# A change to a kernel

A Trainium2 kernel in Tile for eight cores. Each change is traced through the code before it is run; then its result is given, and at the end why.

## The inputs

From the reference program:

~~~python
D_MODEL = 1024
BATCH = 1
SEQ = 1024
DEPTH = 1
CTX_LEN = 256
GRID_W = 64
HEAD_DIM = 64
GQA_HEADS = 8
GQA_KV_HEADS = 2
GQA_GROUP = GQA_HEADS // GQA_KV_HEADS
DIFF_HEADS = 4
DIFF_V_DIM = 2 * HEAD_DIM
MIX_WIDTH = GQA_HEADS * HEAD_DIM + DIFF_HEADS * DIFF_V_DIM
A_Q_COLS = GQA_HEADS * HEAD_DIM
A_KV_COLS = GQA_KV_HEADS * HEAD_DIM
B_QK_COLS = DIFF_HEADS * 2 * HEAD_DIM
B_V_COLS = DIFF_HEADS * DIFF_V_DIM
QKV_COLS = A_Q_COLS + 2 * A_KV_COLS + 2 * B_QK_COLS + B_V_COLS
Q_BLOCK = 128
ROPE_THETA = 10000.0
N_EXPERTS = 32
TOP_K = 4
D_FF = D_MODEL
SWIGLU_ALPHA = 1.702
SWIGLU_LIMIT = 7.0
EXPERT_BLOCK = 128
N_MOD = 6
EPS = 1e-6
kernel_name = 'hybrid_gqa_diffattn_moe_dit_layer'
_drawn_inputs = setup_float32
def setup_float32(seed: int = 0) -> dict:
    key = jax.random.key(0)
    ks = jax.random.split(key, 21)
    f32 = jnp.float32
    nrm = lambda k, shape, s: jax.random.normal(k, shape, f32) * s
    return {
        'x': nrm(ks[0], (BATCH, SEQ, D_MODEL), 1.0),
        'c': nrm(ks[1], (BATCH, D_MODEL), 1.0),
        'ctx': nrm(ks[2], (BATCH, CTX_LEN, D_MODEL), 1.0),
        'c_ctx': nrm(ks[3], (D_MODEL,), 1.0),
        'w_ada': nrm(ks[4], (DEPTH, D_MODEL, N_MOD * D_MODEL), 0.5 * D_MODEL ** -0.5),
        'b_ada': nrm(ks[5], (DEPTH, N_MOD * D_MODEL), 0.02),
        'g_attn': 1.0 + nrm(ks[6], (DEPTH, D_MODEL), 0.05),
        'w_qkv': nrm(ks[7], (DEPTH, D_MODEL, QKV_COLS), D_MODEL ** -0.5),
        'gqa_q_norm': 1.0 + nrm(ks[8], (DEPTH, HEAD_DIM), 0.05),
        'gqa_k_norm': 1.0 + nrm(ks[9], (DEPTH, HEAD_DIM), 0.05),
        'diff_lambda': nrm(ks[10], (DEPTH, 4, HEAD_DIM), 0.1),
        'diff_subln': 1.0 + nrm(ks[11], (DEPTH, DIFF_V_DIM), 0.05),
        'w_o': nrm(ks[12], (DEPTH, MIX_WIDTH, D_MODEL), MIX_WIDTH ** -0.5),
        'g_ffn': 1.0 + nrm(ks[13], (DEPTH, D_MODEL), 0.05),
        'w_router': nrm(ks[14], (DEPTH, D_MODEL, N_EXPERTS), D_MODEL ** -0.5),
        'b_router': nrm(ks[15], (DEPTH, N_EXPERTS), 0.01),
        'w_in': nrm(ks[16], (DEPTH, N_EXPERTS, D_MODEL, 2 * D_FF), D_MODEL ** -0.5),
        'b_in': nrm(ks[17], (DEPTH, N_EXPERTS, 2 * D_FF), 0.02),
        'w_out': nrm(ks[18], (DEPTH, N_EXPERTS, D_FF, D_MODEL), D_FF ** -0.5),
        'b_out': nrm(ks[19], (DEPTH, N_EXPERTS, D_MODEL), 0.02),
        'g_final': 1.0 + nrm(ks[20], (D_MODEL,), 0.05),
    }
def setup_float32(seed=0):
    import zlib
    import numpy as np
    out = dict(_drawn_inputs(seed))
    spreads = {}
    factors = {'g_attn': 5.981,
     'gqa_q_norm': 8.0,
     'gqa_k_norm': 8.0,
     'diff_lambda': 3.655,
     'diff_subln': 3.831,
     'b_router': 21.079,
     'b_in': 23.407,
     'b_out': 29.661,
     'g_ffn': 3.292}
    for name, (base, spread) in spreads.items():
        noise = np.random.default_rng([zlib.crc32(name.encode()), seed]).standard_normal(out[name].shape)
        drawn = base * np.exp(spread * noise) if base else spread * noise
        out[name] = __import__('jax').numpy.asarray(drawn.astype(out[name].dtype))
    for name, factor in factors.items():
        out[name] = (out[name] * factor).astype(out[name].dtype)
    return out
def setup_inputs():
    return {k: jnp.asarray(v).astype(jnp.bfloat16) for k, v in setup_float32(0).items()}
~~~

## The kernel

This version passes the check below. Parts that the changes do not touch are left out, as marked.

~~~python
import math
import numpy as np
import concourse.bass as bass
from concourse import mybir
F32 = mybir.dt.float32
BF = mybir.dt.bfloat16
FR = mybir.dt.float32r
F16 = mybir.dt.float16
U32 = mybir.dt.uint32
ALU = mybir.AluOpType
AF = mybir.ActivationFunctionType
AX = mybir.AxisListType
GROUPS = [list(range(8))]
EPS = 1e-6
CAP = 192
BLKS = [(0, 128), (128, 64)]
def input_shard_spec():
    ex = ("core_a", "core_b", "hbm")
    return {
        "w_in": (None, ex, None, None),
        "b_in": (None, ex, None),
        "w_out": (None, ex, None, None),
        "b_out": (None, ex, None),
    }
def _tables():
    rows = 1024 // 64
    row = np.repeat(np.arange(rows, dtype=np.float32), 64)
    col = np.tile(np.arange(64, dtype=np.float32), rows)
    inv = 10000.0 ** (-np.arange(16, dtype=np.float32) / 16)
    ang = np.stack([row[:, None] * inv, col[:, None] * inv], axis=1).astype(np.float32)
    cos, sin = np.cos(ang), np.sin(ang)
    c = np.stack([cos, cos], axis=2).reshape(1024, 64)
    s = np.stack([-sin, sin], axis=2).reshape(1024, 64)
    f = lambda a: a.reshape(8, 128, 64).transpose(1, 0, 2).reshape(128, 512)
    return np.concatenate([f(c), f(s)], axis=1).astype(np.float32)
def _consts():
    p = np.arange(128, dtype=np.float32)[:, None]
    return np.concatenate(
        [
            np.eye(128, dtype=np.float32),
            np.tile(np.arange(1, CAP + 1, dtype=np.float32)[None, :], (128, 1)),
            p + 1,
# ... lines 43 to 48 stand in the diff
def kernel(tc, ins, outs):
    nc = tc.nc
    V, A, P, T, S = nc.vector, nc.scalar, nc.gpsimd, nc.tensor, nc.sync
    out = outs[0]
    x_in, ctx_in = ins["x"][0], ins["ctx"][0]
    w_ada, b_ada, w_qkv = ins["w_ada"][0], ins["b_ada"][0], ins["w_qkv"][0]
    w_in, w_out = ins["w_in"][0], ins["w_out"][0]
# ... lines 56 to 66 stand in the diff
        def at(name, shape, dt, off):
            return ar.tile(shape, dt, name=name, tag=name, offset=off)
# ... lines 69 to 111 stand in the diff
            A.dma_start(
                out=x_sb[:, 2 + 2 * i : 4 + 2 * i, :],
                in_=x_in[256 * i : 256 * i + 256, :].rearrange("(t p) d -> p t d", p=128),
            )
        S.dma_start(out=gq[:, 0, :], in_=ins["gqa_q_norm"][0].partition_broadcast(128))
        S.dma_start(out=gq[:, 1, :], in_=ins["gqa_k_norm"][0].partition_broadcast(128))
        tabs = at("tabs", [128, 2, 8, 64], F32, 139776)
        S.dma_start(out=tabs[:], in_=tab[:, :].rearrange("p (a t f) -> p a t f", a=2, t=8))
        S.dma_start(out=wa2[:], in_=w_ada[:, bass.ds(pid * 512 + 2048, 512)].rearrange("(k p) c -> p k c", p=128))
        cst = sm.tile([128, NCST - 128], F32, name="cst")
        S.dma_start(out=cst[:], in_=cst_d[:, 128:NCST])
        dl = sm.tile([128, 4, 64], BF, name="dl")
        S.dma_start(out=dl[:], in_=ins["diff_lambda"][0].partition_broadcast(128))
        subg = sm.tile([128, 128], BF, name="subg")
        S.dma_start(out=subg[:], in_=ins["diff_subln"][0].partition_broadcast(128))
        brt = sm.tile([128, 32], BF, name="brt")
        S.dma_start(out=brt[:], in_=ins["b_router"][0].partition_broadcast(128))
        wrt = sm.tile([128, 8, 32], BF, name="wrt")
        S.dma_start(out=wrt[:], in_=ins["w_router"][0].rearrange("(k p) c -> p k c", p=128))
        idf = idf[:]
        iota1 = cst[:, 0:CAP]
# ... lines 133 to 142 stand in the diff
        P.memset(half[:], -0.5)
        zt = sm.tile([128, 1024], BF, name="zt")
        P.memset(zt[:], 0.0)
# ... lines 146 to 162 stand in the diff
        mods = sm.tile([128, 8, 5], F32, name="mods")
        m2r = sm.tile([4, 128], F32, name="m2r")
# ... lines 165 to 181 stand in the diff
                sc4[:, :, 2:4].rearrange("p k v -> p v k"), sf[:], sc4[:, :, 0:2].rearrange("p k v -> p v k"), ALU.subtract
            )
            mp = pp.tile([128, 2, 4], F32, name="mp", tag="mm")
# ... lines 185 to 196 stand in the diff
                inc = cc.remote_dma_broadcast_einops(
                    mods[:], mx[:], remote_sem=cc.sems[0], repeat="R p i -> S p R i"
                )
                cc.wait_inc(cc.sems[0], inc, acquire=[mods[:]])
            for t in range(10):
                if t < 2:
                    A.activation(scr[:], x_sb[:, t, :], AF.Square, accum_out=ss[:, t : t + 1])
                tp = pp.tile([128, 8, 128], BF, name="tp", tag="tp")
                for k in range(8):
                    T.transpose(tp[:, k, :], x_sb[:, t, k * 128 : k * 128 + 128], idb[:])
# ... lines 207 to 237 stand in the diff
                        bp[:, 0 : 448 - c0],
                        shh[:, v, k : k + 1].to_broadcast([128, 128]),
                        wq[:, k, c0:448],
                        start=k == 0,
                        stop=k == 7,
                    )
                A.copy(bt[:], bp[:, 0 : 448 - c0])
            mp2 = pp.tile([128, 4, 2], F32, name="mp2", tag="mm")
            for i in range(4):
                for k in range(8):
                    T.matmul(mp2[:, i, :], wa2[:, k, i * 128 : i * 128 + 128], sc4[:, k, 0:4:2], start=k == 0, stop=k == 7)
            m2s = sm.tile([128, 4, 2], F32, name="m2s")
# ... lines 250 to 256 stand in the diff
            with tc.collective(replica_groups=GROUPS, shared_outs=[modrow_d[:, :]], sems=1) as cc:
                inc = cc.remote_dma_broadcast_einops(
                    modrow_d[:, :], m2r[:], remote_sem=cc.sems[0], repeat="R i p -> S (R i) p"
# ... lines 260 to 269 stand in the diff
                        T.matmul(
                            ps[:, 0 : 448 - c0], xT[:, k, t * 128 : t * 128 + 128], w[:, k, :], start=k == 0, stop=k == 7
                        )
                    V.scalar_tensor_tensor(
                        rows[:, t, c0:448],
                        ps[:, 0 : 448 - c0],
                        rs[:, t : t + 1],
                        (bc if t < 2 else bx)[:],
# ... lines 278 to 327 stand in the diff
        x1 = at("x1", [128, 1024], F32, 61440)
        gff = at("gff", [128, 1024], BF, 65536)
        gfi = at("gfi", [128, 1024], BF, 67584)
        S.dma_start(out=wo[:], in_=ins["w_o"][0].rearrange("(k p) c -> p k c", p=128))
        S.dma_start(
            out=rowb[:].rearrange("p a b -> p (a b)"),
            in_=modrow_d[:, :].flatten().partition_broadcast(128),
        )
        S.dma_start(out=gff[:], in_=ins["g_ffn"][0].partition_broadcast(128))
        S.dma_start(out=gfi[:], in_=ins["g_final"][:].partition_broadcast(128))
        S.dma_start(out=boutb[:], in_=b_out.partition_broadcast(128))
        S.dma_start(
            out=y_d[:, :].rearrange("(a p) d -> p a d", p=128), in_=zt[:].unsqueeze(1).to_broadcast([128, 10, 1024])
        )
        chunks = []
        def wchunk(e, kind, h):
            i = len(chunks)
            ct = at(f"wc{i}", [128, 8, 512] if kind < 2 else [128, 4, 1024], BF, 69632 + 8192 * (i % 10))
# ... lines 346 to 363 left out
        mxp = sm.tile([128, 2, 8, 2], F32, name="mxp")
        mxb = sm.tile([128, 16 + 128], BF, name="mxb")
        P.memset(mxb[:], 0.0)
        with tc.psum_pool(name="ps2", bufs=2, reuse_waits="tile") as pp, tc.psum_pool(
            name="ps2b", bufs=3, reuse_waits="tile"
        ) as pst, tc.psum_pool(name="ps2c", bufs=1, reuse_waits="tile") as ppv:
            def maxpass(c, h):
                for i in (4 * h, 4 * h + 2):
                    for q in (i, i + 1):
                        sp = pp.tile([128, 1024], F32, name="sp", tag="sp")
                        for n in range(2):
                            T.matmul(
                                sp[:, n * 512 : n * 512 + 512],
                                qT[c][:, q * 128 : q * 128 + 128],
                                kT[c][:, n * 512 : n * 512 + 512],
# ... lines 379 to 381 left out
                        V.tensor_reduce(mxp[:, c, q, 0:1], sp[:], axis=AX.X, op=ALU.max)
                    sp = pp.tile([128, 1024], F32, name="sp", tag="sp")
                    for n in range(2):
                        T.matmul(
                            sp[:, n * 512 : n * 512 + 256],
                            qT[c][:, (i + n) * 128 : (i + n) * 128 + 128],
                            kT[c][:, 1024:1280],
                            start=True,
                            stop=True,
                        )
                    V.tensor_reduce(
                        mxp[:, c, i : i + 2, 1],
                        sp[:].rearrange("p (n f) -> p n f", n=2)[:, :, 0:256],
                        axis=AX.X,
# ... lines 396 to 406 stand in the diff
                npt[0] += 1
                for kt in range(10):
                    st = pst.tile([128, 512], F32, name="st", tag="st")
                    T.matmul(
                        st[:], kT[c][:, kt * 128 : kt * 128 + 128], qT[c][:, h * 512 : h * 512 + 512], start=True, stop=True
                    )
                    A.activation(pt[:, kt, :], st[:], AF.Exp, scale=0.125)
                v, dv, o0 = ((va, 64, 0), (vb, 128, 64))[c]
                for i in range(4):
                    po = ppv.tile([128, 129], F32, name="po", tag="po")
                    for kt in range(10):
                        T.matmul(
                            po[:, 0 : dv + 1], pt[:, kt, i * 128 : i * 128 + 128], v[:, kt, :], start=kt == 0, stop=kt == 9
                        )
# ... lines 421 to 427 stand in the diff
                    maxpass(*order[n + 1])
                expv(*ch)
        with tc.collective(replica_groups=GROUPS, shared_outs=[recv[:]], sems=1) as cc:
            inc = cc.remote_dma_broadcast_einops(recv[:], send[:], remote_sem=cc.sems[0], rearrange="R p S f -> S p R f")
            cc.wait_inc(cc.sems[0], inc, acquire=[recv[:]])
        lp = sm.tile([128, 2, 64], F32, name="lp")
        V.tensor_tensor(lp[:], dl[:, 0:4:2, :], dl[:, 1:4:2, :], ALU.mult)
        ls = sm.tile([128, 2], F32, name="ls")
        V.tensor_reduce(ls[:], lp[:], axis=AX.X, op=ALU.add)
# ... lines 437 to 450 stand in the diff
            sqd = at("sqd", [128, 4, 128], F32, 0)
            V.tensor_tensor(sqd[:], dd[:], dd[:], ALU.mult)
            s4 = sm.tile([128, 4], F32, name="s4")
            V.tensor_reduce(s4[:], sqd[:], axis=AX.X, op=ALU.add)
            r4 = sm.tile([128, 4], F32, name="r4")
            rsqrt(r4[:], s4[:], 4, 1.0 / 128)
            V.tensor_scalar(r4[:], r4[:], 1.0 - (0.8 - 0.6 * math.exp(0.0)), None, op0=ALU.mult)
            P.tensor_copy(mix[:, 0:512].rearrange("p (r f) -> p r f", r=8), recv[:, :, 0:64])
            for hh in range(4):
# ... lines 460 to 478 stand in the diff
            A.activation(sqx[:], x1[:], AF.Square, accum_out=s1[:])
            r1 = sm.tile([128, 1], F32, name="r1")
            rsqrt(r1[:], s1[:], 1, 1.0 / 1024)
# ... lines 482 to 501 stand in the diff
            lgs = sm.tile([128, 32], F32, name="lgs")
            V.tensor_tensor(lgs[:], lg[:], brt[:], ALU.add)
            m8 = sm.tile([128, 8], F32, name="m8")
            V.max(m8[:], lgs[:])
            ngm = sm.tile([128, 1], F32, name="ngm")
            V.tensor_scalar(ngm[:], m8[:, 0:1], -1.0, None, op0=ALU.mult)
            ex = sm.tile([128, 32], F32, name="ex")
            A.activation(ex[:], lgs[:], AF.Exp, bias=ngm[:])
            gsum = sm.tile([128, 1], F32, name="gsum")
# ... lines 511 to 542 stand in the diff
        with tc.psum_pool(name="ps5", bufs=2, reuse_waits="tile") as pp, tc.psum_pool(
            name="ps5b", bufs=3, reuse_waits="tile"
        ) as pf:
            nslot = [0]
            def ew(name, shape, dt, off):
                nslot[0] += 1
                return at(f"{name}_{nslot[0]}", shape, dt, off)
            def dispatch(e):
                b = e % 2
                base = 154272 if b else 0
                sh = ew("S", [128, 8, CAP], F16, base)
                V.tensor_tensor(
                    sh[:],
                    iota1.unsqueeze(1).to_broadcast([128, 8, CAP]),
                    ptok[:, :, e : e + 1].to_broadcast([128, 8, CAP]),
# ... lines 558 to 560 left out
                for bi, (b0, bn) in enumerate(BLKS):
                    mpp = pp.tile([128, 3], F32, name="mpp", tag="mpp")
                    for j in range(8):
                        T.matmul(mpp[0:bn, :], sh[:, j, b0 : b0 + bn], meta[:, j, e, :], start=j == 0, stop=j == 7)
# ... lines 565 to 583 left out
                    V.scalar_tensor_tensor(
                        isx[0:bn], idf_[0:bn, 0:1], -1.0, idf_[0:bn, 1:2], op0=ALU.add, op1=ALU.add
# ... lines 586 to 588 left out
            def ffn(e, wt, disp):
                base, r = disp
                xgT = ew("xgT", [128, 8, CAP], BF, base + 7168)
                for kk in range(2):
                    tpx = pp.tile([128, 4, CAP], BF, name="tpx", tag="tpx")
                    for k in range(4):
                        for bi, (b0, bn) in enumerate(BLKS):
                            kx = kk * 4 + k
                            T.transpose(tpx[:, k, b0 : b0 + bn], r[bi][2][0:bn, kx * 128 : kx * 128 + 128], idb[0:bn, 0:bn])
                    (A.copy if kk else V.tensor_copy)(xgT[:, kk * 4 : kk * 4 + 4, :], tpx[:])
                act = ew("act", [128, 8, CAP], BF, base + 10240)
                for f in range(8):
                    h, fo = f // 4, (f % 4) * 128
                    hp = pf.tile([128, 2, CAP], F32, name="hp", tag="hp")
                    for gl in range(2):
                        for k in range(8):
                            T.matmul(
                                hp[:, gl, :], wt[gl, h][:, k, fo : fo + 128], xgT[:, k, :], start=k == 0, stop=k == 7
# ... lines 607 to 613 stand in the diff
                    th = wk.tile([128, CAP], F32, name="th")
                    A.activation(th[:], xgl[:], AF.Tanh, scale=0.851)
                    tt = wk.tile([128, CAP], F32, name="tt")
                    V.scalar_tensor_tensor(tt[:], th[:], 1.0, xgl[:], op0=ALU.add, op1=ALU.mult)
                    V.scalar_tensor_tensor(act[:, f, :], xl[:], -6.0, tt[:], op0=ALU.max, op1=ALU.mult)
                for bi, (b0, bn) in enumerate(BLKS):
                    ms, isx, _ = r[bi]
                    ys = ew("ys", [128, 1024], F32, 20480 + 4096 * bi)
                    yb = ew("yb", [128, 1024], BF, 28672 + 2048 * bi)
                    for n in range(2):
                        sl = slice(n * 512, n * 512 + 512)
                        yp = pp.tile([128, 512], F32, name="yp", tag="mpp")
                        for f in range(8):
                            T.matmul(
                                yp[0:bn, :], act[:, f, b0 : b0 + bn], wt[2, f // 4][:, f % 4, sl], start=f == 0, stop=f == 7
                            )
                        V.scalar_tensor_tensor(
                            ys[0:bn, sl], yp[0:bn, :], 0.5, boutb[0:bn, e, sl], op0=ALU.mult, op1=ALU.add
                        )
                        A.mul(yb[0:bn, sl], ys[0:bn, sl], ms[0:bn, 2:3])
                    P.indirect_dma_start(
                        out=y_d[:, :],
                        out_offset=bass.IndirectOffsetOnAxis(ap=isx[0:bn, 0:1], axis=0),
                        in_=yb[0:bn, :],
                        in_offset=None,
                        compute_op=ALU.add,
                    )
# ... lines 641 to 647 stand in the diff
            )
            disp = dispatch(0)
            for e in range(4):
                nxt = dispatch(e + 1) if e < 3 else None
# ... lines 652 to 655 left out
        with tc.psum_pool(name="ps6", bufs=2, reuse_waits="tile") as pp:
            yrs = [at(f"yr{n}", [128, 8, 512], BF, 20480 + 8192 * n) for n in range(2)]
            with tc.collective(replica_groups=GROUPS, shared_outs=[y[:] for y in yrs], sems=2) as cc:
                incs = [
                    cc.remote_dma_broadcast_einops(
                        yrs[n][:],
                        y_d[0:1024, n * 512 : n * 512 + 512],
                        remote_sem=cc.sems[n],
                        rearrange="R (S p) f -> S p R f",
                        sizes=dict(p=128),
# ... lines 666 to 668 left out
                for n in range(2):
                    cc.wait_inc(cc.sems[n], incs[n], acquire=[yrs[n][:]])
            for n in range(2):
                sl = slice(n * 512, n * 512 + 512)
# ... lines 673 to 684 left out
            for n in range(2):
                sl = slice(n * 512, n * 512 + 512)
                V.scalar_tensor_tensor(obs[n][:], x1[:, sl], r9[:], gfi[:, sl], op0=ALU.mult, op1=ALU.mult)
        with tc.collective(replica_groups=GROUPS, shared_outs=[y[:] for y in fins], sems=2) as cc:
            incs = [
                cc.remote_dma_broadcast_einops(fins[n][:], obs[n][:], remote_sem=cc.sems[n], repeat="R p f -> S p R f")
                for n in range(2)
            ]
            for n in range(2):
                cc.wait_inc(cc.sems[n], incs[n], acquire=[fins[n][:]])
        for n in range(2):
            sl = slice(n * 512, n * 512 + 512)
            (S, A)[n].dma_start(out=out[0].rearrange("(r p) d -> p r d", p=128)[:, :, sl], in_=fins[n][:])
~~~

## The check

Each version is built for the chip and then run in the instruction-level simulator with its race detector on. The run must end, and the outputs must be finite and agree with the reference within bounds. A version can fail by a data race, a semaphore race, a deadlock, NaN or inf, wrong values, a read of memory that it has not written, or a refusal by the build. The simulator fills memory that was never written with NaN and refuses most reads of bytes that still belong to an earlier tile. Tile gives a tile its slot at its first write; tiles of one tag take their slots in the order in which the code first writes them, while other ready work may be reordered; a deadlock over slots is found when the kernel is built.

## Change 1, to the kernel above

~~~diff
--- before.py
+++ after.py
@@ -43,6 +43,7 @@
             1025 + p,
             1025 + 128 + p,
             np.tile(np.arange(8, dtype=np.float32)[None, :], (128, 1)),
+            np.triu(np.ones((128, 128), dtype=np.float32)),
         ],
         axis=1,
     ).astype(np.float32)
@@ -56,11 +57,10 @@
     b_in, b_out = ins["b_in"][0], ins["b_out"][0]
     tab = nc.inline_tensor(_tables(), name="rope_tab")
     cst_d = nc.inline_tensor(_consts(), name="const_tab")
-    NCST = 128 + CAP + 3 + 8
+    NCST = 128 + CAP + 3 + 8 + 128
     modrow_d = nc.dram_tensor("modrow", [32, 128], F32)
     h2_d = nc.dram_tensor("h2all", [1024, 1024], BF)
     y_d = nc.dram_tensor("ypart", [1280, 1024], BF)
-    fin_d = nc.dram_tensor("finall", [1024, 1024], BF)
     with tc.sbuf_pool(name="arena", bufs=1) as ar, tc.sbuf_pool(name="sm", bufs=1) as sm, tc.sbuf_pool(
         name="wk", bufs=2
     ) as wk:
@@ -69,43 +69,47 @@
         x_sb = at("x_sb", [128, 10, 1024], BF, 0)
         xT = at("xT", [128, 8, 1280], FR, 20480)
         wx = at("wx", [128, 8, 448], FR, 61440)
-        wcx = at("wcx", [128, 8, 320], FR, 75776)
-        wq = at("wq", [128, 8, 448], BF, 86016)
-        rows = at("rows", [128, 10, 448], F32, 93184)
-        TC = at("TC", [128, 8, 4, 64], F32, 111104)
-        TS = at("TS", [128, 8, 4, 64], F32, 119296)
+        wcx = at("wcx", [128, 8, 384], FR, 75776)
+        wq = at("wq", [128, 8, 448], BF, 88064)
+        rows = at("rows", [128, 10, 448], F32, 95232)
+        TC = at("TC", [128, 8, 2, 64], F32, 113152)
+        TS = at("TS", [128, 8, 2, 64], F32, 117248)
         wa1 = at("wa1", [128, 8, 256], BF, 127488)
         wa2 = at("wa2", [128, 8, 512], BF, 131584)
-        qk = at("qk", [128, 10, 4, 65], FR, 143872)
+        qk = at("qk", [128, 10, 4, 64], FR, 143872)
         qT = [at(f"qT{c}", [128, 1024], FR, 154272 + 4096 * c) for c in range(2)]
         kT = [at(f"kT{c}", [128, 1280], FR, 162464 + 5120 * c) for c in range(2)]
-        vec = sm.tile([128, 128], BF, name="vec")
+        vec = sm.tile([16, 128], BF, name="vec")
+        vec2 = sm.tile([128, 128], BF, name="vec2")
         gq = sm.tile([128, 2, 64], BF, name="gq")
         pid = S.partition_id()
+        warm = sm.tile([128, 1], F32, name="warm")
+        V.memset(warm[:], 0.0)
+        A.activation(warm[:], warm[:], AF.Exp)
         S.dma_start(out=vec[0:8, :], in_=ins["c"][0].rearrange("(a b) -> a b", b=128))
         A.dma_start(out=vec[8:16, :], in_=ins["c_ctx"][:].rearrange("(a b) -> a b", b=128))
         idf = sm.tile([128, 128], F32, name="idf")
         A.dma_start(out=idf[:], in_=cst_d[:, 0:128])
         wa1v = w_ada[:, bass.ds(pid * 256, 256)].rearrange("(k p) c -> p k c", p=128)
         S.dma_start(out=wa1[:, 0:4], in_=wa1v[:, 0:4])
+        xo = sm.tile([128, 1024], BF, name="xo")
+        A.dma_start(out=vec2[0:8, :], in_=ins["g_attn"][0].rearrange("(a b) -> a b", b=128))
         S.dma_start(out=wa1[:, 4:8], in_=wa1v[:, 4:8])
-        xo = sm.tile([128, 1024], BF, name="xo")
-        A.dma_start(out=vec[16:24, :], in_=ins["g_attn"][0].rearrange("(a b) -> a b", b=128))
-        A.dma_start(out=vec[30:94, :], in_=b_in.rearrange("e (a b) -> (e a) b", b=128))
-        S.dma_start(out=vec[24:26, :], in_=b_ada[bass.ds(pid * 256, 256)].rearrange("(a b) -> a b", b=128))
-        S.dma_start(out=vec[26:30, :], in_=b_ada[bass.ds(pid * 512 + 2048, 512)].rearrange("(a b) -> a b", b=128))
+        S.dma_start(out=vec2[8:10, :], in_=b_ada[bass.ds(pid * 256, 256)].rearrange("(a b) -> a b", b=128))
+        S.dma_start(out=vec2[10:14, :], in_=b_ada[bass.ds(pid * 512 + 2048, 512)].rearrange("(a b) -> a b", b=128))
+        A.dma_start(out=vec2[14:78, :], in_=b_in.rearrange("e (a b) -> (e a) b", b=128))
         S.dma_start(out=xo[:], in_=x_in[bass.ds(pid * 128, 128), :])
         A.dma_start(out=x_sb[:, 0:2, :], in_=ctx_in.rearrange("(t p) d -> p t d", p=128))
         wqv = w_qkv.rearrange("(k p) c -> p k c", p=128)
         kv = pid // 4
         dh = pid // 2
         for lo, w, src in (
-            (128, 64, kv * 64 + 512),
+            (64, 64, kv * 64 + 512),
             (192, 64, pid * 64 + 1280),
             (256, 64, kv * 64 + 640),
             (320, 128, dh * 128 + 1792),
             (0, 64, pid * 64),
-            (64, 64, pid * 64 + 768),
+            (128, 64, pid * 64 + 768),
         ):
             S.dma_start(out=wq[:, :, lo : lo + w], in_=wqv[:, :, bass.ds(src, w)])
         for i in range(4):
@@ -133,10 +137,14 @@
         pcol = cst[:, CAP : 1 + CAP]
         trash = [cst[:, 1 + CAP : 2 + CAP], cst[:, 2 + CAP : 3 + CAP]]
         jrow = cst[:, 3 + CAP : 11 + CAP]
+        trih = sm.tile([128, 128], F16, name="trih")
+        onesh = sm.tile([128, 128], F16, name="onesh")
+        P.memset(onesh[:], 1.0)
         idb = sm.tile([128, 128], BF, name="idb")
         idr = sm.tile([128, 128], FR, name="idr")
         idh = sm.tile([128, 128], F16, name="idh")
         V.tensor_copy(idb[:], idf)
+        P.tensor_copy(trih[:], cst[:, 11 + CAP : 139 + CAP])
         V.tensor_copy(idr[:], idf)
         P.tensor_copy(idh[:], idf)
         half = sm.tile([128, 32], F32, name="half")
@@ -146,17 +154,17 @@
         for c in range(2):
             P.memset(qT[c][64:128, :].bitcast(F32), 0.0)
             P.memset(kT[c][64:128, :].bitcast(F32), 0.0)
+            P.memset(kT[c][64:65, :].bitcast(F32), 1.0)
         def rsqrt(dst, src, n, scale):
             tmp = wk.tile([128, n], F32, name="rsq", tag=f"rsq{n}")
             V.tensor_scalar(tmp[:], src, scale, EPS, op0=ALU.mult, op1=ALU.add)
             P.tensor_tensor(dst, tmp[:], half[:, 0:n], ALU.pow)
-        vcol = sm.tile([128, 94], F32, name="vcol")
+        vcol = sm.tile([128, 78], F32, name="vcol")
+        vc = sm.tile([128, 16], F32, name="vc")
         va = sm.tile([128, 10, 65], F16, name="va")
         vb = sm.tile([128, 10, 129], F16, name="vb")
         P.memset(va[:, :, 64:65], 1.0)
         P.memset(vb[:, :, 128:129], 1.0)
-        P.memset(qk[:, :, 0:2, 0:1].bitcast(F32), 0.0)
-        P.memset(qk[:, :, 2:4, 0:1].bitcast(F32), 1.0)
         lam = sm.tile([128, 1], F32, name="lam")
         ss = sm.tile([128, 10], F32, name="ss")
         rs = sm.tile([128, 10], F32, name="rs")
@@ -165,17 +173,17 @@
         av = sm.tile([128, 2, 8], F32, name="av")
         shh = sm.tile([128, 2, 8], F16, name="shh")
         bx = sm.tile([128, 448], F32, name="bx")
-        bc = sm.tile([128, 320], F32, name="bc")
+        bc = sm.tile([128, 384], F32, name="bc")
         with tc.psum_pool(name="ps1", bufs=2) as pp:
-            vps = pp.tile([128, 94], BF, name="vps", tag="tp")
-            T.transpose(vps[:], vec[0:94, :], idb[0:94, 0:94])
-            V.tensor_copy(vcol[:], vps[:])
+            vps = pp.tile([128, 16], BF, name="vps", tag="tp")
+            T.transpose(vps[:], vec[:], idb[0:16, 0:16])
+            V.tensor_copy(vc[:], vps[:])
             e1 = sm.tile([128, 16], F32, name="e1")
-            A.activation(e1[:], vcol[:, 0:16], AF.Exp, scale=-1.0)
+            A.activation(e1[:], vc[:], AF.Exp, scale=-1.0)
             V.tensor_scalar(e1[:], e1[:], 1.0, None, op0=ALU.add)
             V.reciprocal(e1[:], e1[:])
             sf = sm.tile([128, 2, 8], F32, name="sf")
-            V.tensor_tensor(sf[:].rearrange("p v k -> p (v k)"), vcol[:, 0:16], e1[:], ALU.mult)
+            V.tensor_tensor(sf[:].rearrange("p v k -> p (v k)"), vc[:], e1[:], ALU.mult)
             sc4 = sm.tile([128, 8, 4], BF, name="sc4")
             V.tensor_copy(sc4[:, :, 0:2].rearrange("p k v -> p v k"), sf[:])
             V.tensor_tensor(
@@ -185,12 +193,15 @@
             for i in range(2):
                 for k in range(8):
                     T.matmul(mp[:, i, :], wa1[:, k, i * 128 : i * 128 + 128], sc4[:, k, :], start=k == 0, stop=k == 7)
+            vps2 = pp.tile([128, 78], BF, name="vps2", tag="tp")
+            T.transpose(vps2[:], vec2[0:78, :], idb[0:78, 0:78])
+            V.tensor_copy(vcol[:], vps2[:])
             m1s = sm.tile([128, 2, 4], F32, name="m1s")
             V.tensor_copy(m1s[:], mp[:])
             mx = sm.tile([128, 5], F32, name="m1")
             m1 = mx[:, 0:4].rearrange("p (a b) -> p a b", a=2)
             V.tensor_tensor(m1, m1s[:, :, 0:2], m1s[:, :, 2:4], ALU.add)
-            V.tensor_tensor(m1, m1, vcol[:, 24:26].unsqueeze(2).to_broadcast([128, 2, 2]), ALU.add)
+            V.tensor_tensor(m1, m1, vcol[:, 8:10].unsqueeze(2).to_broadcast([128, 2, 2]), ALU.add)
             scr = at("scr", [128, 1024], BF, 93184)
             A.activation(scr[:], xo[:], AF.Square, accum_out=mx[:, 4:5])
             with tc.collective(replica_groups=GROUPS, shared_outs=[mods[:]], sems=1) as cc:
@@ -207,31 +218,33 @@
                 (V.tensor_copy if t % 2 == 0 else A.copy)(xT[:, :, t * 128 : t * 128 + 128], tp[:])
             V.tensor_copy(ss[:, 2:10], mods[:, :, 4])
             rsqrt(rs[:], ss[:], 10, 1.0 / 1024)
-            for c, g in ((0, 0), (2, 1)):
+            for g in range(2):
                 P.tensor_tensor(
-                    TC[:, :, c, :], tabs[:, 0], gq[:, g, :].unsqueeze(1).to_broadcast([128, 8, 64]), ALU.mult
+                    TC[:, :, g, :], tabs[:, 0], gq[:, g, :].unsqueeze(1).to_broadcast([128, 8, 64]), ALU.mult
                 )
                 for h in range(2):
                     for a in range(2):
                         lo, sw = a * 32 + h * 16, a * 32 + (1 - h) * 16
                         P.tensor_tensor(
-                            TS[:, :, c, lo : lo + 16],
+                            TS[:, :, g, lo : lo + 16],
                             tabs[:, 1, :, lo : lo + 16],
                             gq[:, g, sw : sw + 16].unsqueeze(1).to_broadcast([128, 8, 16]),
                             ALU.mult,
                         )
-                P.tensor_copy(TC[:, :, c + 1, :], tabs[:, 0])
-                P.tensor_copy(TS[:, :, c + 1, :], tabs[:, 1])
             md_ = sm.tile([128, 16, 2], F32, name="md_")
             V.tensor_copy(md_[:].rearrange("p (r i) v -> p r (i v)", i=2), mods[:, :, 0:4])
             md = md_[:]
             for v in range(2):
-                V.scalar_tensor_tensor(av[:, v, :], md[:, 8:16, v], 1.0, vcol[:, 16:24], op0=ALU.add, op1=ALU.mult)
+                V.scalar_tensor_tensor(av[:, v, :], md[:, 8:16, v], 1.0, vcol[:, 0:8], op0=ALU.add, op1=ALU.mult)
                 V.tensor_copy(shh[:, v, :], md[:, 0:8, v])
             for k in range(8):
-                V.tensor_scalar(wcx[:, k, :], wq[:, k, 128:448], av[:, 1, k : k + 1], None, op0=ALU.mult)
-                A.mul(wx[:, k, :], wq[:, k, :], av[:, 0, k : k + 1])
-            for v, (bt, c0) in enumerate(((bx, 0), (bc, 128))):
+                V.tensor_scalar(wcx[:, k, :], wq[:, k, 64:448], av[:, 1, k : k + 1], None, op0=ALU.mult)
+            for k in range(8):
+                if k % 3 == 2:
+                    P.tensor_scalar(wx[:, k, :], wq[:, k, :], av[:, 0, k : k + 1], None, op0=ALU.mult)
+                else:
+                    A.mul(wx[:, k, :], wq[:, k, :], av[:, 0, k : k + 1])
+            for v, bt, c0 in ((1, bc, 64), (0, bx, 0)):
                 bp = pp.tile([128, 448], F32, name="bp", tag="mm")
                 for k in range(8):
                     T.matmul(
@@ -250,7 +263,7 @@
             V.tensor_copy(m2s[:], mp2[:])
             m2 = sm.tile([128, 4], F32, name="m2")
             V.tensor_tensor(m2[:], m2s[:, :, 0], m2s[:, :, 1], ALU.add)
-            V.tensor_tensor(m2[:], m2[:], vcol[:, 26:30], ALU.add)
+            V.tensor_tensor(m2[:], m2[:], vcol[:, 10:14], ALU.add)
             m2p = pp.tile([4, 128], F32, name="m2p", tag="mm")
             T.transpose(m2p[:], m2[:], idf)
             V.tensor_copy(m2r[:], m2p[:])
@@ -260,10 +273,56 @@
                 )
                 cc.wait_inc(cc.sems[0], inc, acquire=[modrow_d[:, :]])
             rv = rows[:].rearrange("p t (c f) -> p t c f", f=64)
-            for g, (t0, t1) in enumerate(((0, 2), (2, 6), (6, 10))):
+            ev = [0]
+            def heads_t(t0, t1, chs):
+                n = t1 - t0
+                for ch in chs:
+                    tq = pp.tile([128, 512], F32, name="tq", tag="tq")
+                    for j in range(n):
+                        T.matmul(tq[0:64, j * 128 : j * 128 + 128], qk[:, t0 + j, ch, :], idr[:], start=True, stop=True)
+                    off = (t0 if ch % 2 else t0 - 2) * 128
+                    dst = (kT if ch % 2 else qT)[ch // 2]
+                    ev[0] += 1
+                    (A.copy if ev[0] % 3 else V.tensor_copy)(dst[0:64, off : off + n * 128], tq[0:64, 0 : n * 128])
+            def rope(t0, half, tab_c, tab_s):
+                u = t0 - 2
+                c0 = 128 * half
+                t1_ = at(f"ropa{t0}{half}", [128, 4, 128], F32, 8192 * (t0 // 6) + 4096 * half)
+                t2_ = at(f"ropb{t0}{half}", [128, 4, 128], F32, 8192 * (t0 // 6) + 4096 * half + 2048)
+                rr = rows[:, t0 : t0 + 4, c0 : c0 + 128]
+                P.tensor_tensor(
+                    t1_[:].rearrange("p t (c f) -> p t c f", f=64),
+                    rr.rearrange("p t (c f) -> p t c f", f=64),
+                    tab_c,
+                    ALU.mult,
+                )
+                if half:
+                    r5 = rr.rearrange("p t (c b h f) -> p t c b h f", c=2, h=2, f=16)
+                    o5 = t2_[:].rearrange("p t (c b h f) -> p t c b h f", c=2, h=2, f=16)
+                    s5 = tab_s.rearrange("p t (b h f) -> p t b h f", h=2, f=16)
+                    for h in range(2):
+                        for c in range(2):
+                            V.tensor_tensor(o5[:, :, c, :, h, :], r5[:, :, c, :, 1 - h, :], s5[:, :, :, h, :], ALU.mult)
+                else:
+                    r5 = rr.rearrange("p t (b h f) -> p t b h f", h=2, f=16)
+                    o5 = t2_[:].rearrange("p t (b h f) -> p t b h f", h=2, f=16)
+                    s5 = tab_s.rearrange("p t c (b h f) -> p t (c b) h f", h=2, f=16)
+                    for h in range(2):
+                        V.tensor_tensor(o5[:, :, :, h, :], r5[:, :, :, 1 - h, :], s5[:, :, :, h, :], ALU.mult)
+                V.tensor_tensor(
+                    qk[:, t0 : t0 + 4, 2 * half : 2 * half + 2, :],
+                    t1_[:].rearrange("p t (c f) -> p t c f", f=64),
+                    t2_[:].rearrange("p t (c f) -> p t c f", f=64),
+                    ALU.add,
+                )
+            s2 = sm.tile([128, 10, 2], F32, name="s2")
+            r2 = sm.tile([128, 10, 2], F32, name="r2")
+            P.memset(s2[:], 1.0)
+            jk = sm.tile([128, 64], F32, name="jk")
+            for t0, t1 in ((0, 2), (2, 6), (6, 10)):
                 n = t1 - t0
                 for t in range(t0, t1):
-                    c0 = 128 if t < 2 else 0
+                    c0 = 64 if t < 2 else 0
                     w = wcx if t < 2 else wx
                     ps = pp.tile([128, 448], F32, name="ps", tag="qkv")
                     for k in range(8):
@@ -278,50 +337,34 @@
                         op0=ALU.mult,
                         op1=ALU.add,
                     )
-                A.copy(va[:, t0:t1, 0:64], rv[:, t0:t1, 4, :])
-                A.copy(vb[:, t0:t1, 0:128], rows[:, t0:t1, 320:448])
-                c0, ns = (2, 1) if g == 0 else (0, 2)
-                nv = rv[:, t0:t1, c0:3:2, :]
-                sq = at(f"sqh{g}", [128, n, ns, 64], F32, 16384 + 2048 * (g % 2))
-                P.tensor_tensor(sq[:], nv, nv, ALU.mult)
-                s2 = wk.tile([128, n, ns], F32, name="s2", tag="s2")
-                V.tensor_reduce(s2[:], sq[:], axis=AX.X, op=ALU.add)
-                r2 = wk.tile([128, n, ns], F32, name="r2", tag="r2")
-                rsqrt(r2[:].rearrange("p a b -> p (a b)"), s2[:].rearrange("p a b -> p (a b)"), n * ns, 1.0 / 64)
-                V.tensor_tensor(nv, nv, r2[:].unsqueeze(3).to_broadcast([128, n, ns, 64]), ALU.mult)
-                if g == 0:
-                    V.tensor_tensor(
-                        qk[:, 0:2, 2, 1:65], rv[:, 0:2, 2, :], gq[:, 1, :].unsqueeze(1).to_broadcast([128, 2, 64]), ALU.mult
-                    )
-                    V.tensor_copy(qk[:, 0:2, 3, 1:65], rv[:, 0:2, 3, :])
+                    for c in range(1 if t < 2 else 0, 2):
+                        A.activation(jk[:], rv[:, t, c, :], AF.Square, accum_out=s2[:, t, c : c + 1])
+                rsqrt(
+                    r2[:, t0:t1].rearrange("p a b -> p (a b)"), s2[:, t0:t1].rearrange("p a b -> p (a b)"), 2 * n, 1.0 / 64
+                )
+                if t0 == 0:
+                    V.tensor_copy(qk[:, 0:2, 3, :], rv[:, 0:2, 3, :])
+                    heads_t(0, 2, (3,))
+                    for t in range(2):
+                        V.scalar_tensor_tensor(
+                            qk[:, t, 1, :], rv[:, t, 1, :], r2[:, t, 1:2], gq[:, 1, :], op0=ALU.mult, op1=ALU.mult
+                        )
+                    heads_t(0, 2, (1,))
                 else:
                     u = t0 - 2
-                    t1_ = at(f"ropa{g}", [128, 4, 256], F32, 8192 * (g - 1))
-                    t2_ = at(f"ropb{g}", [128, 4, 256], F32, 8192 * (g - 1) + 4096)
-                    rr = rows[:, t0:t1, 0:256]
-                    P.tensor_tensor(t1_[:], rr, TC[:, u : u + 4].rearrange("p t c f -> p t (c f)"), ALU.mult)
-                    r5 = rr.rearrange("p t (b h f) -> p t b h f", h=2, f=16)
-                    s5 = TS[:, u : u + 4].rearrange("p t c (b h f) -> p t (c b) h f", h=2, f=16)
-                    o5 = t2_[:].rearrange("p t (b h f) -> p t b h f", h=2, f=16)
-                    for h in range(2):
-                        V.tensor_tensor(o5[:, :, :, h, :], r5[:, :, :, 1 - h, :], s5[:, :, :, h, :], ALU.mult)
-                    V.tensor_tensor(
-                        qk[:, t0:t1, :, 1:65],
-                        t1_[:].rearrange("p t (c f) -> p t c f", f=64),
-                        t2_[:].rearrange("p t (c f) -> p t c f", f=64),
-                        ALU.add,
-                    )
-                for c in range(2):
-                    for ch, dst in ((2 + c, kT[c]), (c, qT[c])):
-                        if ch < 2 and g == 0:
-                            continue
-                        tq = pp.tile([128, 512], F32, name="tq", tag="tq")
-                        for j in range(n):
-                            T.matmul(
-                                tq[0:65, j * 128 : j * 128 + 128], qk[:, t0 + j, ch, :], idr[:], start=True, stop=True
-                            )
-                        off = (t0 if ch >= 2 else t0 - 2) * 128
-                        A.copy(dst[0:65, off : off + n * 128], tq[0:65, 0 : n * 128])
+                    rope(
+                        t0,
+                        1,
+                        tabs[:, 0, u : u + 4].unsqueeze(2).to_broadcast([128, 4, 2, 64]),
+                        tabs[:, 1, u : u + 4],
+                    )
+                    heads_t(t0, t1, (3, 2))
+                    nv = rv[:, t0:t1, 0:2, :]
+                    V.tensor_tensor(nv, nv, r2[:, t0:t1].unsqueeze(3).to_broadcast([128, n, 2, 64]), ALU.mult)
+                    rope(t0, 0, TC[:, u : u + 4], TS[:, u : u + 4])
+                    heads_t(t0, t1, (1, 0))
+                P.tensor_copy(va[:, t0:t1, 0:64], rv[:, t0:t1, 4, :])
+                A.copy(vb[:, t0:t1, 0:128], rows[:, t0:t1, 320:448])
         wo = at("wo", [128, 8, 1024], BF, 20480)
         rowb = at("rowb", [128, 4, 1024], F32, 36864)
         boutb = at("boutb", [128, 4, 1024], BF, 53248)
@@ -396,11 +439,11 @@
                         op=ALU.max,
                     )
                 j = c * 8 + 4 * h
-                V.tensor_tensor(mxb[:, j : j + 4], mxp[:, c, 4 * h : 4 * h + 4, 0], mxp[:, c, 4 * h : 4 * h + 4, 1], ALU.max)
+                V.tensor_tensor(mxb[:, 64 + j : 68 + j], mxp[:, c, 4 * h : 4 * h + 4, 0], mxp[:, c, 4 * h : 4 * h + 4, 1], ALU.max)
                 rp = pst.tile([128, 512], F32, name="rp", tag="st")
                 for n in range(4):
                     T.matmul(rp[:, n * 128 : n * 128 + 128], mxb[:, j + n : j + n + 128], idb[:], start=True, stop=True)
-                A.mul(qT[c][0:1, h * 512 : h * 512 + 512], rp[0:1, :], -1.0)
+                A.mul(qT[c][64:65, h * 512 : h * 512 + 512], rp[64:65, :], -1.0)
             npt = [0]
             def expv(c, h):
                 pt = at(f"pt{c}{h}", [128, 10, 512], F16, 10240 * (npt[0] % 2))
@@ -421,7 +464,7 @@
                     rec = wk.tile([128, 1], F32, name="rec", tag="rec")
                     V.reciprocal(rec[:], po[:, dv : dv + 1])
                     A.mul(send[:, 4 * h + i, o0 : o0 + dv], po[:, 0:dv], rec[:])
-            order = [(0, 0), (0, 1), (1, 0), (1, 1)]
+            order = [(1, 0), (1, 1), (0, 0), (0, 1)]
             maxpass(*order[0])
             for n, ch in enumerate(order):
                 if n + 1 < 4:
@@ -437,14 +480,14 @@
         A.activation(ls[:], ls[:], AF.Exp)
         V.tensor_tensor(lam[:], ls[:, 1:2], ls[:, 0:1], ALU.subtract)
         V.tensor_scalar(lam[:], lam[:], -(0.8 - 0.6 * math.exp(0.0)), None, op0=ALU.add)
-        gt_all = at("gt_all", [4, 8, 128], F32, 16384)
+        gtok = sm.tile([128, 8, 4], F32, name="gtok")
         with tc.psum_pool(name="ps3", bufs=2, reuse_waits="tile") as pp:
             dd = at("dd", [128, 4, 128], F32, 154272)
             mix = at("mix", [128, 1024], F16, 156320)
             mixT = at("mixT", [128, 8, 128], F16, 158368)
-            h2 = at("h2", [128, 1024], F32, 160416)
+            h2 = at("h2", [128, 1024], FR, 160416)
             h2b = at("h2b", [128, 1024], BF, 164512)
-            h2T = at("h2T", [128, 8, 128], F32, 166560)
+            h2T = at("h2T", [128, 8, 128], FR, 166560)
             V.scalar_tensor_tensor(
                 dd[:], recv[:, 1:8:2, 64:192], lam[:], recv[:, 0:8:2, 64:192], op0=ALU.mult, op1=ALU.add
             )
@@ -460,19 +503,22 @@
                 V.scalar_tensor_tensor(
                     mix[:, 512 + hh * 128 : 640 + hh * 128], dd[:, hh, :], r4[:, hh : hh + 1], subg[:], op0=ALU.mult, op1=ALU.mult
                 )
-            mt = pp.tile([128, 8, 128], F16, name="mt", tag="a")
-            for k in range(8):
-                T.transpose(mt[:, k, :], mix[:, k * 128 : k * 128 + 128], idh[:])
-            A.copy(mixT[:, 0:4], mt[:, 0:4])
-            V.tensor_copy(mixT[:, 4:8], mt[:, 4:8])
+            for kk in range(2):
+                mt = pp.tile([128, 4, 128], F16, name="mt", tag="a")
+                for k in range(4):
+                    kx = 4 * kk + k
+                    T.transpose(mt[:, k, :], mix[:, kx * 128 : kx * 128 + 128], idh[:])
+                (V.tensor_copy if kk else A.copy)(mixT[:, 4 * kk : 4 * kk + 4], mt[:])
             A2 = rowb[:, 2, :]
             V.scalar_tensor_tensor(A2, A2, 1.0, gff[:], op0=ALU.add, op1=ALU.mult)
+            pws = [pp.tile([128, 512], F32, name=f"pw{n}", tag="b") for n in range(2)]
+            for kk in range(2):
+                for n in range(2):
+                    for k in range(4 * kk, 4 * kk + 4):
+                        T.matmul(pws[n][:], mixT[:, k, :], wo[:, k, n * 512 : n * 512 + 512], start=k == 0, stop=k == 7)
             for n in range(2):
                 sl = slice(n * 512, n * 512 + 512)
-                pw = pp.tile([128, 512], F32, name="pw", tag="b")
-                for k in range(8):
-                    T.matmul(pw[:], mixT[:, k, :], wo[:, k, sl], start=k == 0, stop=k == 7)
-                V.tensor_tensor(x1[:, sl], pw[:], rowb[:, 0, sl], ALU.mult)
+                V.tensor_tensor(x1[:, sl], pws[n][:], rowb[:, 0, sl], ALU.mult)
                 V.tensor_tensor(x1[:, sl], x1[:, sl], xo[:, sl], ALU.add)
             s1 = sm.tile([128, 1], F32, name="s1")
             sqx = at("sqx", [128, 1024], F32, 2048)
@@ -482,20 +528,20 @@
             for n in range(2):
                 sl = slice(n * 512, n * 512 + 512)
                 V.scalar_tensor_tensor(h2[:, sl], x1[:, sl], r1[:], A2[:, sl], op0=ALU.mult, op1=ALU.mult)
-                V.tensor_tensor(h2[:, sl], h2[:, sl], rowb[:, 1, sl], ALU.add)
-                A.copy(h2b[:, sl], h2[:, sl])
+                V.tensor_tensor(h2[:, sl], h2[:, sl].bitcast(F32), rowb[:, 1, sl], ALU.add)
+                A.copy(h2b[:, sl], h2[:, sl].bitcast(F32))
             with tc.collective(replica_groups=GROUPS, shared_outs=[h2_d[:, :]], sems=1) as cc:
                 inc = cc.remote_dma_broadcast_einops(
                     h2_d[:, :], h2b[:], remote_sem=cc.sems[0], repeat="R p f -> S (R p) f"
                 )
                 cc.wait_inc(cc.sems[0], inc, acquire=[h2_d[:, :]])
-            wrf = sm.tile([128, 8, 32], F32, name="wrf")
+            wrf = sm.tile([128, 8, 32], FR, name="wrf")
             P.tensor_copy(wrf[:], wrt[:])
             lg = pp.tile([128, 32], F32, name="lg", tag="c")
             for n in range(2):
                 ht = pp.tile([128, 4, 128], F32, name="ht", tag="b")
                 for k in range(4):
-                    T.transpose(ht[:, k, :], h2[:, (4 * n + k) * 128 : (4 * n + k) * 128 + 128], idf)
+                    T.matmul(ht[:, k, :], h2[:, (4 * n + k) * 128 : (4 * n + k) * 128 + 128], idr[:], start=True, stop=True)
                 A.copy(h2T[:, 4 * n : 4 * n + 4], ht[:])
             for k in range(8):
                 T.matmul(lg[:], h2T[:, k, :], wrf[:, k, :], start=k == 0, stop=k == 7)
@@ -511,32 +557,27 @@
             V.scalar_tensor_tensor(ex[:], lgs[:], m8[:, 3:4], ex[:], op0=ALU.is_ge, op1=ALU.mult, accum_out=gsum[:])
             V.reciprocal(gsum[:], gsum[:])
             V.tensor_scalar(ex[:], ex[:], gsum[:], None, op0=ALU.mult)
-            gtp = pp.tile([32, 128], F32, name="gtp", tag="c")
-            T.transpose(gtp[:], ex[:], idf)
-            gts = sm.tile([32, 128], F32, name="gts")
-            V.tensor_copy(gts[:], gtp[:])
-            with tc.collective(replica_groups=GROUPS, shared_outs=[gt_all[:]], sems=1) as cc:
+            with tc.collective(replica_groups=GROUPS, shared_outs=[gtok[:]], sems=1) as cc:
                 inc = cc.remote_dma_broadcast_einops(
-                    gt_all[:], gts[:], remote_sem=cc.sems[0], rearrange="R (S e) t -> S e R t", sizes=dict(e=4)
-                )
-                cc.wait_inc(cc.sems[0], inc, acquire=[gt_all[:]])
-        gtok = sm.tile([128, 8, 4], F32, name="gtok")
+                    gtok[:], ex[:], remote_sem=cc.sems[0], rearrange="R p (S e) -> S p R e", sizes=dict(e=4)
+                )
+                cc.wait_inc(cc.sems[0], inc, acquire=[gtok[:]])
         ptok = sm.tile([128, 8, 4], F32, name="ptok")
+        mskh = sm.tile([128, 8, 4], F16, name="mskh")
         meta = sm.tile([128, 8, 4, 3], F16, name="meta")
         with tc.psum_pool(name="ps4", bufs=1, reuse_waits="tile") as pp:
-            gf = gt_all[:].rearrange("e r t -> e (r t)")
-            msk = at("msk", [4, 1024], F32, 154272)
-            cum = at("cum", [4, 1024], F32, 158368)
-            V.tensor_scalar(msk[:], gf, 0.0, None, op0=ALU.is_gt)
-            V.tensor_tensor_scan(cum[:], msk[:], msk[:], 0.0, ALU.add, ALU.bypass)
-            V.tensor_tensor(cum[:], cum[:], msk[:], ALU.mult)
-            gp = pp.tile([128, 8, 4], F32, name="gp")
+            V.tensor_scalar(mskh[:], gtok[:], 0.0, None, op0=ALU.is_gt)
             cp = pp.tile([128, 8, 4], F32, name="cp")
-            for j in range(8):
-                T.transpose(gp[:, j, :], gt_all[:, j, :], idf[0:4, 0:4])
-                T.transpose(cp[:, j, :], cum[:, j * 128 : j * 128 + 128], idf[0:4, 0:4])
-            V.tensor_copy(gtok[:], gp[:])
-            V.tensor_copy(ptok[:], cp[:])
+            T.matmul(cp[:], trih[:], mskh[:], start=True, stop=False)
+            for j in range(7):
+                T.matmul(
+                    cp[:, j + 1 : 8, :],
+                    onesh[:],
+                    mskh[:, j : j + 1, :].to_broadcast([128, 7 - j, 4]),
+                    start=False,
+                    stop=j == 6,
+                )
+            V.tensor_tensor(ptok[:], cp[:], mskh[:], ALU.mult)
             P.tensor_copy(meta[:, :, :, 0], pcol.unsqueeze(2).to_broadcast([128, 8, 4]))
             P.tensor_copy(meta[:, :, :, 1], jrow.unsqueeze(2).to_broadcast([128, 8, 4]))
             V.tensor_copy(meta[:, :, :, 2], gtok[:])
@@ -607,7 +648,7 @@
                             )
                     xgl = wk.tile([128, CAP], F32, name="xgl")
                     V.tensor_scalar(
-                        xgl[:], hp[:, 0, :], vcol[:, 30 + e * 16 + f : 31 + e * 16 + f], 7.0, op0=ALU.add, op1=ALU.min
+                        xgl[:], hp[:, 0, :], vcol[:, 14 + e * 16 + f : 15 + e * 16 + f], 7.0, op0=ALU.add, op1=ALU.min
                     )
                     xl = wk.tile([128, CAP], F32, name="xl")
                     V.tensor_scalar(xl[:], hp[:, 1, :], bl1[:, e * 8 + f : e * 8 + f + 1], 8.0, op0=ALU.add, op1=ALU.min)
@@ -641,7 +682,7 @@
             bl1 = sm.tile([128, 32], F32, name="bl1")
             V.tensor_scalar(
                 bl1[:].rearrange("p (e f) -> p e f", e=4),
-                vcol[:, 30:94].rearrange("p (e g f) -> p e g f", e=4, g=2)[:, :, 1, :],
+                vcol[:, 14:78].rearrange("p (e g f) -> p e g f", e=4, g=2)[:, :, 1, :],
                 1.0,
                 None,
                 op0=ALU.add,
~~~

### Trace

1. The hunks in diff order.
   - `_consts` and `NCST`: a 128-column upper triangle is appended and `NCST` grows by 128. `fin_d` goes.
   - Arena: `wcx` becomes [128,8,384]; `wq` moves to 88064, `rows` to 95232, `TC` to 113152, `TS` to 117248; `qk` loses its 65th column.
   - Loads: `vec` splits into `vec` [16] and `vec2` [128]; `warm` is added; columns of `wq` are reordered.
   - Constants: `trih`, `onesh`; row 64 of `kT` is set to 1; `vcol` has 78 columns, `vc` has 16.
   - ps1 front: two transposes `vps`, `vps2` on tag `tp`; `vcol` indices shift by 16. `scr` stays at 93184.
   - TC/TS keep two heads; `wcx` and `wx` loops split, some on `P`; the `bc`/`bx` order changes.
   - QKV loop: `heads_t`, `rope`, `s2`, `r2`, `jk`.
   - maxpass: the maximum moves to row 64; `order` changes.
   - ps3: `h2`, `h2T`, `wrf` in FR; `mt` in two tiles; `pws` interleaved.
   - Routing: `gtok` collective, matmul prefix sum in `cp`.
   - ffn: `vcol` base 14.

2. Constants. Columns are 128 + 192 + 1 + 1 + 1 + 8 + 128 = 459, and `NCST` = 128 + 192 + 3 + 8 + 128 = 459. `cst` has 331 columns, and `cst[:, 11 + CAP : 139 + CAP]` is 203:331. This closes.

3. Arena extents in bytes per partition.
   - `x_sb` 0 to 20480; `xT` 8·1280·4 = 40960, to 61440.
   - `wx` 14336, to 75776; `wcx` 8·384·4 = 12288, to 88064.
   - `wq` 8·448·2 = 7168, 88064 to 95232.
   - `rows` 10·448·4 = 17920, to 113152; `TC` 4096, to 117248; `TS` 4096, to 121344.
   - `wa1` 127488 to 131584; `wa2` to 139776; `tabs` to 143872.
   - `qk` 10·4·64·4 = 10240, to 154112; `qT[0]` starts at 154272.
   These named tiles do not collide. The temporary ones remain to be placed.

4. Temporary tiles. `t1_` and `t2_` in `rope` take 2048 bytes each: for `t0` = 2 they span 0 to 8192, for `t0` = 6 they span 8192 to 16384. They lie in `x_sb`, whose last readers are the transposes that fill `xT`, upstream of the QKV matmuls. They wait for a release that comes without them.

5. `scr = at("scr", [128, 1024], BF, 93184)` takes 2048 bytes, 93184 to 95232. Before the change `wq` ended at 86016 + 7168 = 93184 and `rows` began at 93184, so `scr` borrowed the start of `rows`, not yet written. After the change 93184 to 95232 is the last 2048 bytes of `wq`. In `wq`, 896 bytes make a k-slice, so offset 5120 to 7168 is the tail of k = 5 and all of k = 6 and 7. Question: is `wq` live when `scr` is first written?

6. First writes. `S.dma_start(out=wq[:, :, lo : lo + w], ...)` stands in the load section, directly after the load of `xo` on the same queue, and needs no computed data. The first write of `scr` is `A.activation(scr[:], xo[:], AF.Square, accum_out=mx[:, 4:5])`, which must wait for the data of `xo`. The `wq` loads come first in the code and are ready earlier, so `wq` holds its bytes when `scr` asks for them.

7. Last reads of `wq`. They are `V.tensor_scalar(wcx[:, k, :], wq[:, k, 64:448], av[:, 1, k : k + 1], ...)`, the `wx` loop (`A.mul`, `P.tensor_scalar`), and the `bp` matmuls with `wq[:, k, c0:448]`. For k = 0 and k = 7 alike the scaling reads take a scalar from `av`.

8. Where `av` comes from. `av` reads `md`, copied from `mods`, which is filled by `cc.remote_dma_broadcast_einops(mods[:], mx[:], ...)` and its `wait_inc`. That send reads all of `mx`, including column 4, which is the accumulator output of the activation writing `scr`. The `bp` matmuls likewise take `shh`, copied from `md`.

9. The circle closes. `scr` gets its bytes only when `wq` is released; the release depends on every accessor of `wq`; the scaling reads among them need `av`; `av` needs `mods`; `mods` needs `mx[:, 4:5]`; that is made by the first write of `scr`. Could the opposite order escape, with `scr` placed first and `wq` after its last use at `t` < 2? It would require the activation to precede DMAs that are earlier in the code and wait for nothing computed. Nothing printed leads there. The cycle stands as a slot deadlock, visible to the build on every core.

10. Remaining places: vectors and PSUM in ps1. `vec` rows 0 to 15 are all loaded before `vps`; `vec2` rows 0 to 7, 8 to 9, 10 to 13 and 14 to 77 cover `vec2[0:78, :]`. Printed tags `tp`, `mm`, `qkv`, `tq` with two buffers of at most one bank make 8 banks, which fits.

11. maxpass. The stationary window `mxb[:, j + n : j + n + 128]` has column 64 + j + n at output row 64, where the maximum of block j + n sits; the largest end is 15 + 128 = 143 of 144. `rp[64:65, :]` goes to row 64 of `qT`, and row 64 of `kT` is 1. The values are right.

12. QKV data. `s2` is memset to 1.0, so the unused context column in `r2` is finite. Column blocks are q, k, second q, second k, v, second v at 0, 64, 128, 192, 256, 320, the first four matching channels 0 to 3 in `heads_t`. The operations given to `P` here touch no PSUM, which the Trainium skill bars to GpSimd (PSUM reference).

13. Routing. `trih` is upper triangular, so `trih.T @ mskh` sums tokens k ≤ m; each `onesh` matmul adds block j to blocks j+1 to 7. The first matmul starts the group over all 32 columns and the rest accumulate within it, as the PSUM page describes. `pws` holds two groups in two separate tiles. The reduced-precision router could flip near ties; the Trainium skill does not give FR's rounding, so this is only a possibility.

14. Weighing. The one fault certain from the printed addresses is `scr` on top of the live tail of `wq`. Were the build to let the tile through, reads of `wq` for k = 5 to 7 would hit bytes of another tile, but slot assignment is met first. The forecast is that the build reports a deadlock in which the first write of `scr` waits for a release of `wq` that depends on it.

Verdict before the run: it deadlocks (chance of passing: 4 in 100).

### Result

The version deadlocked.

~~~text
concourse.bass_interp.DeadlockException: Deadlock detected!
Tile scr_239 (needed by I-240, InstActivation from kernel.py::206) is waiting for a slot of tag 'scr' (without tag= or offset=, a tile's tag is its name) of pool 'arena' (bufs=1); live tiles on the bytes of that tag's free slots: wq_107.
Tile wo_676 (needed by I-682, InstDMACopy from kernel.py::374) is waiting for a slot of tag 'wo' (without tag= or offset=, a tile's tag is its name) of pool 'arena' (bufs=1); live tiles on the bytes of that tag's free slots: xT_104.
Tile boutb_678 (needed by I-686, InstDMACopy from kernel.py::381) is waiting for a slot of tag 'boutb' (without tag= or offset=, a tile's tag is its name) of pool 'arena' (bufs=1); live tiles on the bytes of that tag's free slots: xT_104.
Tile wc6_700 (needed by I-701, InstDMACopy from kernel.py::393) is waiting for a slot of tag 'wc6' (without tag= or offset=, a tile's tag is its name) of pool 'arena' (bufs=1); live tiles on the bytes of that tag's free slots: TS_110.
Tile wc7_702 (needed by I-703, InstDMACopy from kernel.py::393) is waiting for a slot of tag 'wc7' (without tag= or offset=, a tile's tag is its name) of pool 'arena' (bufs=1); live tiles on the bytes of that tag's free slots: wa2_112.
Tile wc8_704 (needed by I-705, InstDMACopy from kernel.py::393) is waiting for a slot of tag 'wc8' (without tag= or offset=, a tile's tag is its name) of pool 'arena' (bufs=1); live tiles on the bytes of that tag's free slots: tabs_151, wa2_112.
If tiles on the same bytes must be live at the same time, give one of them other bytes, for example with offset= or a larger ring window.
Core 0, ins I-244, InstRemoteDMABroadcastHostgenTriggerAnt from kernel.py::208 deadlocked waiting for instruction I-240, InstActivation from kernel.py::206 to complete in instruction I-244
[cut]
~~~

## Trying a fix

Steps 5 to 9 found this cycle: the message's `scr_239`, needed by activation I-240, waits on live `wq_107`, and trigger I-244 waits for I-240. `scr` needs 2048 bytes free then; shrunk `TS` leaves 121344 to 127488, while moving `wq` would shift its neighbours.

~~~diff
--- before.py
+++ after.py
@@ -203,5 +203,5 @@
             V.tensor_tensor(m1, m1s[:, :, 0:2], m1s[:, :, 2:4], ALU.add)
             V.tensor_tensor(m1, m1, vcol[:, 8:10].unsqueeze(2).to_broadcast([128, 2, 2]), ALU.add)
-            scr = at("scr", [128, 1024], BF, 93184)
+            scr = at("scr", [128, 1024], BF, 121344)
             A.activation(scr[:], xo[:], AF.Square, accum_out=mx[:, 4:5])
             with tc.collective(replica_groups=GROUPS, shared_outs=[mods[:]], sems=1) as cc:
~~~

`scr` then spans 121344 to 123392, above `TS` and below `wa1` at 127488. Among printed tiles only the later chunk `wc6`, 118784 to 126976, shares those bytes, and the last use of `scr` at `t` = 1 needs nothing from it. The other tiles in the message waited behind the stalled work. A left-out tile in the gap and the `FR` router flipping a near tie remain as risks, both smaller than the evidence for the repair. Chance of passing: 80 in 100.

The patched version passed the check.

The run confirms that `scr` at 121344 ends the deadlock and that nothing else in change 1 fails the check; it was not run on a chip. The patch cures the fault for the check and gives up no part of the change. By the printed offsets, any 2048-byte window that lies within 121344 to 127488 would also keep `scr` off `wq`; only the one at 121344 was run, and left-out lines could place a tile in the rest. The forecast's "only the later chunk `wc6`" is too narrow: `8192 * (i % 10)` gives a `wc16` the same bytes, if left-out lines make that many chunks.

## Why change 1 failed

The rule that decides the case is Tile's: a tile gets its slot at its first write, tiles on the same bytes keep the order of their first writes in the code, and each waits for the last use of the earlier one. A cycle follows when a last use of the earlier tile needs data that the first write of the later one produces. Before the change `wq` ended at 93184, and `scr` borrowed the head of `rows`, which is written only later.

On a chip. The build stops while the instructions are being ordered, so no program exists and nothing reaches a chip.

The trace in hindsight. The forecast was right. Step 5 decided it by setting the unmoved 93184 against the new end of `wq`, and steps 6 to 9 followed the release of `wq` back to `mx[:, 4:5]`; these steps hold. Step 9's doubt about the opposite slot order is settled by the message, in which `wq_107` is live. Step 13's router doubt, left open as a possibility, is answered for this check by the patched version, which keeps those lines. Step 10's PSUM sum counts only printed tags.

To carry over. When arena tiles at fixed offsets are shifted, recompute every other `at(...)` offset placed relative to them, including lines the diff leaves untouched, and check whether the overlapped tile's release depends on the overlapping tile's first write.
